# Six-sublayer modulated trunk: feed-forward, gated-recurrence and spatial-gating blocks

A Trainium2 kernel in raw Bass, and a series of changes to it. Each change is traced through the code, then its result is given.

The kernel runs six residual sublayers over 256 tokens, kept in SBUF as `xres`, with one hand-written instruction stream per engine. SP streams weight units into the eight slots of `w_raw`, ACT and DVE split each into `w_hi` and `w_lo`, and PE forms each product with them as three matmuls into PSUM banks. Pool loads the modulation weights after the first set into `ada_raw`, DVE adds them into `ada_acc`, and `sum_mod` on PE reduces them to the current sublayer's gate and the next one's scale and shift. `turn_x` transposes the normalised tokens, `modulated` and `h_part` apply scale and shift, and `x_add` adds each gated output back to `xres`. All order between engines comes from counted semaphores such as `lo_done`, `x_turned`, `cols_summed` and `x_new`.

## The inputs

The reference program's inputs, by name, type and shape:

~~~text
x: float32 [1, 256, 1024]
c: float32 [1, 1024]
ada_w: float32 [2, 1024, 9216]
ada_b: float32 [2, 9216]
norm_pre: float32 [2, 3, 1024]
norm_post: float32 [2, 3, 1024]
ffn_w_in: float32 [2, 2, 1024, 5632]
ffn_w_out: float32 [2, 2, 2816, 1024]
rg_w_in: float32 [1, 1024, 2048]
rg_conv_w: float32 [1, 4, 1024]
rg_conv_b: float32 [1, 1024]
rg_w_a: float32 [1, 8, 128, 128]
rg_b_a: float32 [1, 1024]
rg_w_x: float32 [1, 8, 128, 128]
rg_b_x: float32 [1, 1024]
rg_lambda: float32 [1, 1024]
rg_w_out: float32 [1, 1024, 1024]
gm_w_in: float32 [1, 1024, 4096]
gm_ln_g: float32 [1, 2048]
gm_ln_b: float32 [1, 2048]
gm_w_s: float32 [1, 8, 128, 128]
gm_b_s: float32 [1, 8, 128]
gm_w_out: float32 [1, 2048, 1024]
~~~

## The kernel

This version passes the check below. Parts that the changes do not touch are left out, as marked.

~~~python
from contextlib import ExitStack
import concourse.bass as bass
from concourse import mybir
ALU = mybir.AluOpType
ACT = mybir.ActivationFunctionType
F32 = mybir.dt.float32
F32R = mybir.dt.float32r
P = 128
EPS = 1e-6
def trunk(nc, x, c, ada_w, ada_b, norm_pre, norm_post, ffn_w_in, ffn_w_out,
          rg_w_in, rg_conv_w, rg_conv_b, rg_w_a, rg_b_a, rg_w_x, rg_b_x,
          rg_lambda, rg_w_out, gm_w_in, gm_ln_g, gm_ln_b, gm_w_s, gm_b_s,
          gm_w_out, out):
    _, SEQ, D = x.shape
    TOKS = SEQ // P
    KD = D // P
    D_FF = ffn_w_out.shape[2]
    KF = D_FF // P
    HEADS, CONV = rg_w_a.shape[1], rg_conv_w.shape[1]
    D_G = gm_w_out.shape[1]
    GROUPS = gm_w_s.shape[1]
    GD = D_G // GROUPS
    DEPTH = ada_w.shape[0]
    N_SUB = 3
    NSUBL = DEPTH * N_SUB
    assert (TOKS, KD, KF % 2, CONV, HEADS, GROUPS, NSUBL) == (2, 8, 0, 4, KD, 8, 6)
    UNIT = 1024
    HALF = 512
    SLOTS = 8
    ROUND = 4
    HEAD = 2
    APART = 6
    TAIL = SLOTS
    TURN_AT = 4
    assert HEAD * ROUND == SLOTS
    subs = []
    units = in_rounds = silus = mixed = pairs = zpairs = 0
    for i in range(NSUBL):
        l, j = divmod(i, N_SUB)
        kind = "ffn" if j != 1 else ("rg" if l % 2 == 0 else "gm")
        kz = {"ffn": KF, "rg": KD, "gm": D_G // P}[kind]
        rounds = {"ffn": D_FF // (HALF // 2), "rg": 2 * D // HALF, "gm": 2 * D_G // HALF}[kind]
        n_pairs = {"ffn": KF // 2, "rg": KD, "gm": kz // 2}[kind]
        subs.append(dict(i=i, l=l, j=j, kind=kind, kz=kz, rounds=rounds, res=1.0 if j == 1 else 0.5,
                         ub=units, rb=in_rounds, sb=silus, mb=mixed, tb=pairs, zb=zpairs))
        subs[-1]["feeds_mixer"] = kind == "ffn" and j == 0
        units += rounds * ROUND + kz
        in_rounds += rounds
        silus += rounds if kind == "ffn" else 0
        mixed += 0 if kind == "ffn" else TOKS * rounds
        pairs += n_pairs
        zpairs += kz // 2
    RG, GM = subs[1], subs[4]
    def out_base(s):
        return s["ub"] + s["rounds"] * ROUND
    def y_bank(s, t):
        if t == 1:
            return 6
        return 2 if (s["rounds"] - 1) % 2 == 0 else 0
    def mod_bank(s):
        return 2 - y_bank(s, 0)
    def cols_bank(m):
        return 4 if m >= 1 else 0
    def turn_bank(n, t):
        return 6 if (n, t) == (0, 1) else 4
    AHEAD = 4
    NEXT_AT = {KF - 12: 0, KF - 8: 1, KF - 4: 2, KF - 1: 3}
    assert len(NEXT_AT) == AHEAD
    MOD_AT = {"ffn": 4, "rg": 7, "gm": 6}
    X_TURN_AT = {"ffn": KF - 4, "rg": KD - 4, "gm": D_G // P - 4}
    ada_v = ada_w.rearrange("l (p k) (b c) -> l k b p c", p=P, c=D)
    adab_v = ada_b.rearrange("l (b c) -> l b c", c=D)
    ffn_in_v = ffn_w_in.rearrange("l s (p k) (g n c) -> l s n p (k g) c", p=P, g=2, c=HALF // 2)
    ffn_out_v = ffn_w_out.rearrange("l s (k p) n -> l s k p n", p=P)
    rg_in_v = rg_w_in.rearrange("l (p k) (n c) -> l n p k c", p=P, c=HALF)
    gm_in_v = gm_w_in.rearrange("l (p k) (n c) -> l n p k c", p=P, c=HALF)
    rg_out_v = rg_w_out.rearrange("l (k p) n -> l k p n", p=P)
    gm_out_v = gm_w_out.rearrange("l (k p) n -> l k p n", p=P)
    ROW_CW = 0
    ROW_CB = ROW_CW + CONV * KD
    ROW_BA, ROW_BX, ROW_LAM, ROW_BS = ROW_CB + KD, ROW_CB + 2 * KD, ROW_CB + 3 * KD, ROW_CB + 4 * KD
    ROWS = ROW_BS + GROUPS
    ctx = ExitStack()
    with ctx:
        def sb(name, shape, dt=F32):
            return ctx.enter_context(nc.sbuf_tensor(name, shape, dt))
        def under(name, shape):
            with nc.sbuf_tensor(name, shape, F32) as t:
                return t
        def sem(name):
            return ctx.enter_context(nc.semaphore(name))
        xres = sb("xres", [P, TOKS, D])
        h_hi = sb("h_hi", [P, KD, SEQ], F32R)
        h_lo = sb("h_lo", [P, KD, SEQ], F32R)
        z_hi_f32 = under("z_hi_f32", [P, KF, SEQ])
        z_hi = sb("z_hi", [P, KF, SEQ], F32R)
        z_lo_f32 = under("z_lo_f32", [P, KF, SEQ])
        z_lo = sb("z_lo", [P, KF, SEQ], F32R)
        w_hi = sb("w_hi", [P, SLOTS, UNIT], F32R)
        w_raw = under("w_raw", [P, SLOTS, UNIT])
# ... lines 101 to 103 left out
        gate_sc = sb("gate_sc", [P, D])
        stage = sb("stage", [P, 2, TOKS, HALF])
        MIX = max(HEADS * (SEQ + CONV - 1) + 2 * HEADS * SEQ, 2 * TOKS * D_G)
        mix = sb("mix", [P, MIX])
        squares = sb("squares", [P, HALF], mybir.dt.bfloat16)
        pre_g = sb("pre_g", [P, NSUBL, KD])
        prm = sb("prm", [P, ROWS])
        ident = sb("ident", [P, P])
# ... lines 112 to 128 left out
        HS = HEADS * SEQ
# ... lines 130 to 132 left out
        rg_a2 = mix[:, o0 + 2 * HS:o0 + 2 * HS + HS // 2].rearrange("p (h t) -> p h t", h=HEADS // 2)
        gm_v = mix[:, 0:TOKS * D_G].rearrange("p (t n) -> p t n", t=TOKS)
        gm_lg = mix[:, TOKS * D_G:(TOKS + 1) * D_G]
        gm_lb = mix[:, (TOKS + 1) * D_G:(TOKS + 2) * D_G]
        y_gated = stage[:, 0, :, :]
        xn_stage = stage[:, 0, :, :].rearrange("p a b -> p (a b)")
        h_stage = stage[:, 1, :, :].rearrange("p a (k t) -> p (a k) t", t=P)
        prm_rows = z_hi_f32[0:ROWS, KF - 1, 0:P]
        gate_w = z_lo_f32[:, KD:2 * KD, :].rearrange("p (g h) (a e) -> p g (h a) e", g=2, a=2)
        gate_t = z_hi_f32[:, KD:2 * KD, :]
        KG = D_G // P
        ws_rows = z_hi_f32[:, KG:KG + 4, :].rearrange("p g (a t) -> p (g a) t", a=2)
        ws_t = z_lo_f32[:, KG:KG + 4, :].rearrange("p g (a t) -> p (g a) t", a=2)
        LAND = 8
        land = mix[:, 0:LAND * D].rearrange("p (s c) -> p s c", s=LAND)
        def pair_of(z, n, it=0, per=0):
            return z[:].rearrange("p (n k) t -> p n k t", k=2)[:, it * per + n]
        ps = ctx.enter_context(nc.psum_tensor("ps", [P, 8, HALF], F32))
# ... lines 151 to 193 left out
        sp_done, sp_read = sem("sp_done"), sem("sp_read")
        out_landed = sem("out_landed")
        block = ctx.enter_context(nc.Block())
        @block.sync
        def _(sync):
            def unit(u, src, n=0, runs=1):
                s = u % SLOTS
                if u >= SLOTS:
                    sync.wait_ge(unit_used, u - SLOTS + 1 + n)
                d = w_raw[:, s, :]
                if runs > 1:
                    d = d.rearrange("p (k c) -> p k c", k=runs)
                sync.dma_start(d, src).then_inc(raw_landed[s], 16)
            def ffn_round(s, r, it=0, per=0):
                v = ffn_in_v[s["l"], s["j"] // 2]
                for q in range(ROUND):
                    unit(s["ub"] + r * ROUND + q, v[it * per + r, :, 4 * q:4 * q + 4, :],
                         n=it * (per * ROUND), runs=4)
            def mixer_round(s, r):
                v = (rg_in_v if s["kind"] == "rg" else gm_in_v)[s["l"] // 2]
                col = r if s["kind"] == "rg" else (r + s["rounds"] // 2) % s["rounds"]
                for q in range(ROUND):
                    unit(s["ub"] + r * ROUND + q, v[col, :, 2 * q:2 * q + 2, :], runs=2)
            sync.dma_start(c_in[:], c.rearrange("b (p k) -> p (b k)", p=P)).then_inc(c_landed, 16)
            for n in range(2 * KD):
                q, k = divmod(n, KD)
                if n >= LAND:
                    sync.wait_ge(land_added, n - LAND + 1)
                sync.dma_start(land[:, n % LAND, :], ada_v[0, k, 1 - q]).then_inc(land_full[n % LAND], 16)
            for s in subs:
                i, kind, R = s["i"], s["kind"], s["rounds"]
                if kind == "ffn":
                    for r in range(HEAD):
                        ffn_round(s, r)
                    with sync.Fori(0, (R - HEAD) // 2) as it:
                        ffn_round(s, HEAD, it, 2)
                        ffn_round(s, HEAD + 1, it, 2)
                    ffn_round(s, R - 1)
                else:
                    for r in range(R):
                        mixer_round(s, r)
                wv = {"ffn": ffn_out_v[s["l"], s["j"] // 2], "rg": rg_out_v[0], "gm": gm_out_v[0]}[kind]
                ob, loops = out_base(s), s["kz"] // SLOTS
                with sync.Fori(0, loops) as it:
                    for o in range(SLOTS):
                        unit(ob + o, wv[it * SLOTS + o], n=it * SLOTS)
                for o in range(loops * SLOTS, s["kz"]):
                    unit(ob + o, wv[o])
            for t in range(TOKS):
                for g in range(2):
                    cols = slice(g * HALF, (g + 1) * HALF)
                    sync.wait_ge(x_new, 4 * (NSUBL - 1) + 2 * t + g + 1)
                    sync.dma_start(out[0, t * P:(t + 1) * P, cols], xres[:, t, cols]).then_inc(out_landed, 16)
            sync.wait_ge(out_landed, 32 * TOKS)
        @block.gpsimd
        def _(pool):
            steps = [0]
            def link(ins):
                steps[0] += 1
                ins.then_inc(pool_step, 1)
                pool.wait_ge(pool_step, steps[0])
            def acc_init(m):
                lo, hi = (1, 3) if m == 0 else ((0, 1) if m == NSUBL else (0, 3))
                if m >= 1:
                    pool.wait_ge(cols_summed, m)
                nc.gpsimd.memset(ada_acc[:, lo:hi, :], 0.0).then_inc(acc_zero, 1)
                pool.wait_ge(acc_zero, m + 1)
                if m >= 1:
                    l, j = divmod(m - 1, N_SUB)
                    pool.dma_start(ada_acc[0:1, 0, :], adab_v[l, 3 * j + 2:3 * j + 3, :]).then_inc(acc_bias, 16)
                if m < NSUBL:
                    l, j = divmod(m, N_SUB)
                    pool.dma_start(ada_acc[0:1, 1:3, :], adab_v[l:l + 1, 3 * j:3 * j + 2, :]).then_inc(acc_bias, 16)
            def ada_load(i, k, it=0):
                l, j = divmod(i, N_SUB)
                l2, j2 = divmod(i + 1, N_SUB)
                blocks = [(l, 3 * j + 2)] + ([(l2, 3 * j2), (l2, 3 * j2 + 1)] if i + 1 < NSUBL else [])
                for q, (lq, b) in enumerate(blocks):
                    if k >= 1:
                        pool.wait_ge(ada_added, 3 * i * KD + len(blocks) * (k - 1) + q + 1 + it * len(blocks))
                    elif i >= 1:
                        pool.wait_ge(ada_added, 3 * (i * KD - 1) + q + 1)
                    pool.dma_start(ada_raw[:, q, :], ada_v[lq, it + k, b]).then_inc(ada_landed[q], 16)
            def next_set(i):
                if i < NSUBL:
                    ada_load(i, 0)
                    acc_init(i + 1)
            def inv_rms(q, wait, n, signal):
                pool.wait_ge(wait, n)
                link(nc.gpsimd.tensor_scalar(msq[:, q:q + 1], sumsq[:, q, 0:1], EPS, sumsq[:, q, 1:2],
                                             ALU.add, ALU.add))
                nc.gpsimd.tensor_tensor(rms[:, q:q + 1], msq[:, q:q + 1], neg_half[:], ALU.pow).then_inc(signal, 1)
            nc.gpsimd.memset(ada_acc[:, 1:3, :], 0.0).then_inc(acc_zero, 1)
            pool.wait_ge(acc_zero, 1)
            pool.dma_start(ada_acc[0:1, 1:3, :], adab_v[0:1, 0:2, :]).then_inc(acc_bias, 16)
            link(nc.gpsimd.memset(ident[:], 0.0))
            nc.gpsimd.memset(ones[:], 1.0).then_inc(consts, 1)
            nc.gpsimd.memset(neg_half[:], -0.5).then_inc(consts, 1)
            nc.gpsimd.affine_select(out=ident[:], in_=ident[:], compare_op=ALU.not_equal, fill=1.0, base=0,
                                    pattern=[[-1, P]], channel_multiplier=1).then_inc(consts, 1)
            pool.wait_ge(consts, 3)
            for t in range(TOKS):
                inv_rms(2 + t, x_sq, 2 * t + 2, x_rms)
            acc_init(1)
            for s in subs:
                i = s["i"]
                if i >= 1:
                    pool.wait_ge(x_new, 4 * i)
                pool.dma_start(gate_sc[:], norm_post[s["l"], s["j"]].partition_broadcast(P)).then_inc(post_landed, 16)
                if s["kind"] == "rg":
                    nc.gpsimd.memset(xb_pad[:, :, 0:CONV - 1], 0.0).then_inc(pads, 1)
                    pool.dma_start(gate_w[:, 0], rg_w_a[0].rearrange("h d e -> d h e")).then_inc(gate_w_landed, 16)
                    pool.dma_start(gate_w[:, 1], rg_w_x[0].rearrange("h d e -> d h e")).then_inc(gate_w_landed, 16)
                if s["kind"] == "gm":
                    pool.dma_start(ws_rows, gm_w_s[0].rearrange("g t s -> t g s")).then_inc(ws_landed, 16)
                first = AHEAD if i > 0 and subs[i - 1]["feeds_mixer"] else 1
                if i == 0:
                    ada_load(i, 0)
                if s["kind"] == "gm":
                    ada_load(i, first)
                    ada_load(i, first + 1)
                    pool.dma_start(gm_lg, gm_ln_g[0].partition_broadcast(P)).then_inc(ln_landed, 16)
                    pool.dma_start(gm_lb, gm_ln_b[0].partition_broadcast(P)).then_inc(ln_landed, 16)
                    ada_load(i, first + 2)
                else:
                    with pool.Fori(0, KD - first) as it:
                        ada_load(i, first, it)
                if s["kind"] == "gm":
                    pool.wait_ge(ws_copied, 2)
                    nc.gpsimd.affine_select(out=ws_t, in_=ws_t, compare_op=ALU.is_ge, fill=0.0, base=0,
                                            pattern=[[0, GROUPS], [1, P]], channel_multiplier=-1).then_inc(ws_masked, 1)
                    for t in range(TOKS):
                        pool.wait_ge(ln_var, t + 1)
                        link(nc.gpsimd.tensor_scalar(ln_ve[:, t:t + 1], ln_mv[:, t, 1:2], EPS, None, ALU.add))
                        nc.gpsimd.tensor_tensor(ln_r[:, t:t + 1], ln_ve[:, t:t + 1], neg_half[:],
                                                ALU.pow).then_inc(ln_rstd, 1)
                    ada_load(i, first + 3)
                if s["kind"] != "rg":
                    next_set(i + 1)
                if s["feeds_mixer"]:
                    for k in range(1, AHEAD):
                        ada_load(i + 1, k)
                for t in range(TOKS):
                    inv_rms(t, y_sq, 4 * i + 2 * t + 2, y_rms)
                    if i + 1 < NSUBL:
                        inv_rms(2 + t, x_sq, 4 * (i + 1) + 2 * t + 2, x_rms)
                if s["kind"] == "rg":
                    next_set(i + 1)
        @block.scalar
        def _(act):
            def hi(u, n=0):
                s = u % SLOTS
                act.wait_ge(raw_landed[s], 16 * (u // SLOTS + 1) + n * (16 // SLOTS))
                nc.scalar.activation(w_hi[:, s, :], w_raw[:, s, :], ACT.Copy).then_inc(hi_done, 1)
            def round_ready(s, r, t, it=0, per=0):
                if t == 0:
                    act.wait_ge(in_ready, s["rb"] + r + 1 + it * per)
                else:
                    act.wait_ge(unit_used, s["ub"] + (r + 1) * ROUND + it * (per * ROUND))
            def silu(s, r, t, it=0, per=0):
                round_ready(s, r, t, it, per)
                p = r % 2
                nc.scalar.activation(stage[:, p, t, 0:HALF // 2], ps[:, 2 * p + t, 0:HALF // 2],
                                     ACT.Silu).then_inc(silu_done, 1)
            def pair_hi(s, n, it=0, per=0):
                act.wait_ge(pair_done, s["tb"] + n + 1 + it * per)
                b = 4 + n % 2
                src = ps[:, b, :].rearrange("p (k t) -> p k t", k=2)
                nc.scalar.activation(pair_of(z_hi, n, it, per), src, ACT.Copy).then_inc(zhi_done, 1)
            before = []
            def mean_square(src, q, g, signal, n):
                if before:
                    act.wait_ge(*before[-1])
                before[:] = [(signal, n)]
                nc.scalar.activation(squares[:], src, ACT.Square, scale=float(D) ** -0.5,
                                     accum_out=sumsq[:, q, g:g + 1]).then_inc(signal, 1)
# ... lines 370 to 378 left out
            def x_square(n, t):
                if n == 0:
                    act.wait_ge(x_landed, 16)
                for g in range(2):
                    if n >= 1:
                        act.wait_ge(x_new, 4 * (n - 1) + 2 * t + g + 1)
                    mean_square(xres[:, t, g * HALF:(g + 1) * HALF], 2 + t, g, x_sq, 4 * n + 2 * t + g + 1)
            def h_part(n, t):
                act.wait_ge(x_turned, 2 * (2 * n + t) + 2)
# ... lines 388 to 394 left out
                for g in range(2):
                    act.wait_ge(h_full[g], 2 * n + t + 1)
                    nc.scalar.activation(h_hi[:, 4 * g:4 * g + 4, t * P:(t + 1) * P], h_stage[:, 4 * g:4 * g + 4, :],
                                         ACT.Copy).then_inc(hhi_done, 1)
            act.dma_start(xres[:], x[0].rearrange("(t p) d -> p t d", p=P)).then_inc(x_landed, 16)
            act.dma_start(pre_g[:], norm_pre.rearrange("l j (p k) -> p (l j) k", p=P)).then_inc(pre_landed, 16)
            for row, src in ((ROW_CW, rg_conv_w.rearrange("l w (k p) -> (l w k) p", p=P)),
# ... lines 402 to 448 left out
                    def stage_round(r, f):
                        for t in range(TOKS):
                            round_ready(s, r, t)
                            nc.scalar.activation(stage[:, r % 2, t, :], ps[:, 2 * (r % 2) + t, :],
                                                 f).then_inc(mix_staged, 1)
# ... lines 454 to 464 left out
                    def gate_tanh(h):
                        act.wait_ge(gates_done, h + 1)
                        b = 6 + h % 2
                        nc.scalar.activation(rg_a[:, h, :], ps[:, b, 0:SEQ], ACT.Tanh, scale=0.5,
                                             bias=sp[:, HBA, h:h + 1]).then_inc(tr_done, 1)
                        nc.scalar.activation(gate_t[:, h, :], ps[:, b, SEQ:2 * SEQ], ACT.Tanh, scale=0.5,
                                             bias=sp[:, HBX, h:h + 1]).then_inc(gates_read, 1)
                    def decay(h):
                        act.wait_ge(tr_done, h + 1)
                        nc.scalar.activation(rg_m[:, h, :], rg_a[:, h, :], ACT.Tanh, scale=sp[:, SP_P, h:h + 1],
                                             bias=sp[:, SP_P, h:h + 1]).then_inc(tan_done, 1)
                        act.wait_ge(tan_done, h + 1)
                        nc.scalar.activation(rg_a[:, h, :], rg_a[:, h, :], ACT.Exp, scale=sp[:, SP_N, h:h + 1],
                                             bias=sp[:, SP_N, h:h + 1]).then_inc(exp_done, 1)
# ... lines 479 to 510 left out
                    def gelu_v(r):
                        for t in range(TOKS):
                            round_ready(s, r, t)
                            nc.scalar.activation(gm_v[:, t, r * HALF:(r + 1) * HALF], ps[:, 2 * (r % 2) + t, :],
                                                 ACT.Gelu_apprx_tanh).then_inc(mix_staged, 1)
                    def gelu_u(r):
                        for t in range(TOKS):
                            round_ready(s, r, t)
                            nc.scalar.activation(stage[:, r % 2, t, :], ps[:, 2 * (r % 2) + t, :],
                                                 ACT.Gelu_apprx_tanh).then_inc(mix_staged, 1)
                    def hi4(r, pairs_at=None):
                        for q in range(4):
                            if q == 3 and pairs_at is not None:
                                pair_hi(s, pairs_at)
                                pair_hi(s, pairs_at + 1)
                            hi(ub + 4 * r + 4 + q)
# ... lines 527 to 574 left out
        def _(dve):
            steps = [0]
            def link(ins):
                steps[0] += 1
                ins.then_inc(dve_step, 1)
                dve.wait_ge(dve_step, steps[0])
            def lo(u, n=0):
                s = u % SLOTS
                dve.wait_ge(hi_done, u + 1 + n)
                nc.vector.tensor_tensor(w_lo[:, s, :], w_raw[:, s, :], w_hi[:, s, :].bitcast(F32),
                                        ALU.subtract).then_inc(lo_done, 1)
            def ada(i, k, it=0):
                n = 3 if i + 1 < NSUBL else 1
                if k == 0:
                    dve.wait_ge(acc_bias, 16 * (1 + 2 * i + (2 if i + 1 < NSUBL else 1)))
                for q in range(n):
                    dve.wait_ge(ada_landed[q], 16 * (i * KD + k + 1) + it * 16)
# ... lines 592 to 596 left out
            def gate_up(s, r, t, it=0, per=0):
                dve.wait_ge(silu_done, 2 * (s["sb"] + r) + t + 1 + it * (2 * per))
                p = r % 2
                nc.vector.tensor_tensor(stage[:, p, t, HALF // 2:], ps[:, 2 * p + t, HALF // 2:],
                                        stage[:, p, t, 0:HALF // 2], ALU.mult).then_inc(z_staged, 1)
            def pair_lo(s, n, it=0, per=0):
                dve.wait_ge(zhi_done, s["zb"] + n + 1 + it * per)
                src = ps[:, 4 + n % 2, :].rearrange("p (k t) -> p k t", k=2)
                nc.vector.tensor_tensor(pair_of(z_lo, n, it, per), src, pair_of(z_hi, n, it, per).bitcast(F32),
                                        ALU.subtract).then_inc(z_ready, 1)
            def y_gate(s, t):
# ... lines 608 to 610 left out
                else:
# ... lines 612 to 614 left out
                    else:
                        dve.wait_ge(x_new, 4 * s["i"] + 2)
                for g in (1, 0):
                    if g == 0:
                        dve.wait_ge(y_sq, 4 * s["i"] + 2 * t + 1)
                    nc.vector.tensor_tensor(y_gated[:, g, :], ps[:, y_bank(s, t) + g, :],
                                            gate_sc[:, g * HALF:(g + 1) * HALF], ALU.mult).then_inc(y_scaled, 1)
            def x_add(s, t):
                dve.wait_ge(y_rms, 2 * s["i"] + t + 1)
                dve.wait_ge(y_scaled, 4 * s["i"] + 2 * t + 2)
                for g in range(2):
                    xg = xres[:, t, g * HALF:(g + 1) * HALF]
                    nc.vector.scalar_tensor_tensor(out=xg, in0=y_gated[:, g, :], scalar=rms[:, t:t + 1], in1=xg,
                                                   op0=ALU.mult, op1=ALU.add).then_inc(x_new, 1)
            def normed(n, t):
                dve.wait_ge(x_rms, 2 * n + t + 1)
                if n == 0 and t == 1:
                    dve.wait_ge(x_turned, 2)
                nc.vector.tensor_scalar(xn_stage, xres[:, t, :], rms[:, 2 + t:3 + t], None,
                                        ALU.mult).then_inc(x_normed, 1)
            def modulated(n, t):
                dve.wait_ge(x_turned, 2 * (2 * n + t) + 1)
                dve.wait_ge(mod_set, n + 1)
                if (n, t) == (0, 1):
                    dve.wait_ge(h_ready, 2)
                for k in range(4):
                    last = nc.vector.tensor_scalar(h_stage[:, k, :], ps[:, turn_bank(n, t), k * P:(k + 1) * P],
                                                   mod_a[:, k:k + 1], mod_b[:, k:k + 1], ALU.mult, ALU.add)
                last.then_inc(h_full[0], 1)
            def h_lo_halves(n, t):
                for g in range(2):
                    dve.wait_ge(hhi_done, 2 * (2 * n + t) + g + 1)
                    sl = (slice(None), slice(4 * g, 4 * g + 4), slice(t * P, (t + 1) * P))
                    nc.vector.tensor_tensor(h_lo[sl], h_stage[:, 4 * g:4 * g + 4, :], h_hi[sl].bitcast(F32),
                                            ALU.subtract).then_inc(h_ready, 1)
            def take_gate(s):
                dve.wait_ge(gate_summed, s["i"] + 1)
                dve.wait_ge(post_landed, 16 * (s["i"] + 1))
                b = mod_bank(s)
                nc.vector.scalar_tensor_tensor(out=gate_sc[:].rearrange("p (a b) -> p a b", a=2),
                                               in0=ps[:, b:b + 2, :], scalar=float(s["res"]),
                                               in1=gate_sc[:].rearrange("p (a b) -> p a b", a=2),
                                               op0=ALU.mult, op1=ALU.mult).then_inc(gate_set, 1)
# ... lines 658 to 665 left out
            def take_mod(s):
                take_gate(s)
                if s["i"] + 1 < NSUBL:
                    take_columns(s["i"] + 1)
            dve.wait_ge(c_done, 1)
# ... lines 671 to 682 left out
                    dve.wait_ge(prm_turned, 1)
                    nc.vector.tensor_copy(prm[:], ps[:, 1, 0:ROWS]).then_inc(prm_done, 1)
                    dve.wait_ge(prm_done, 1)
                    lam = prm[:, ROW_LAM:ROW_LAM + KD]
                    link(nc.vector.tensor_scalar(sp[:, LAM_W, :], lam, -1.0, None, ALU.mult))
                    nc.vector.tensor_tensor(sp[:, LAM_T, :], lam, sp[:, LAM_W, :], ALU.max).then_inc(lam_abs, 1)
                    nc.vector.tensor_scalar(sp[:, HBA, :], prm[:, ROW_BA:ROW_BA + KD], 0.5, None, ALU.mult)
                    nc.vector.tensor_scalar(sp[:, HBX, :], prm[:, ROW_BX:ROW_BX + KD], 0.5, None, ALU.mult)
            lo(0)
            take_columns(0)
            modulated(0, 0)
            normed(0, 1)
            lo(1)
            h_lo_halves(0, 0)
            lo(2)
            modulated(0, 1)
            lo(3)
            h_lo_halves(0, 1)
            for u in range(4, SLOTS):
                lo(u)
            dve.wait_ge(lam_exp, 1)
            e, w, w2, q_, t_ = (sp[:, z, :] for z in (LAM_E, LAM_W, LAM_W2, LAM_Q, LAM_T))
            link(nc.vector.tensor_scalar(w2, e, 2.0, None, ALU.add))
            link(nc.vector.reciprocal(q_, w2))
            link(nc.vector.tensor_tensor(w, e, q_, ALU.mult))
            link(nc.vector.tensor_tensor(w2, w, w, ALU.mult))
            link(nc.vector.tensor_scalar(q_, w2, 1.0 / 15, None, ALU.mult))
            for d in (13, 11, 9, 7, 5, 3):
                link(nc.vector.scalar_tensor_tensor(out=q_, in0=q_, scalar=1.0 / d, in1=w2,
                                                    op0=ALU.add, op1=ALU.mult))
            link(nc.vector.scalar_tensor_tensor(out=w, in0=q_, scalar=1.0, in1=w, op0=ALU.add, op1=ALU.mult))
            link(nc.vector.tensor_scalar(t_, lam, -1.0, 0.0, ALU.mult, ALU.max))
# ... lines 715 to 717 left out
            for s in subs:
                i, kind, ub, ob, R = s["i"], s["kind"], s["ub"], out_base(s), s["rounds"]
                mod_taken = False
                if kind == "ffn":
                    gate_up(s, 0, 0)
                    ada(i, 0)
# ... lines 724 to 739 left out
                    for r in (R - 1, R):
                        for t in range(TOKS):
                            gate_up(s, r - 1, t)
                        for q in range(4):
                            if q == 3:
                                pair_lo(s, r - 1)
                            lo(ub + 4 * r + 4 + q)
                            if r == R and q == 0:
                                ada(i, 7)
                        if r < R:
                            ada(i, 6)
                    for o in range(8, s["kz"]):
                        lo(ob + o)
                        if o == 9:
                            take_mod(s)
                        if o in NEXT_AT and s["feeds_mixer"]:
                            ada(i + 1, NEXT_AT[o])
                elif kind == "rg":
                    def conv(heads):
                        dve.wait_ge(rg_pair_read, heads[-1] // 2 + 1)
# ... lines 760 to 769 left out
                    def gate_math(h):
                        hh = (slice(None), slice(h, h + 2), slice(None))
                        dve.wait_ge(gates_read, h + 2)
                        link(nc.vector.scalar_tensor_tensor(out=rg_x[hh], in0=gate_t[hh], scalar=1.0,
# ... lines 774 to 808 left out
                    def hs_gated(n):
                        dve.wait_ge(pair_done, s["tb"] + KD // 2 + n + 1)
                        nc.vector.tensor_tensor(rg_x[:, 2 * n:2 * n + 2, :], rg_m[:, 2 * n:2 * n + 2, :],
                                                ps[:, 4 + n, :].rearrange("p (k t) -> p k t", k=2),
                                                ALU.mult).then_inc(hs_done, 1)
                    def hs_lo(n):
                        pr = (slice(None), slice(2 * n, 2 * n + 2), slice(None))
                        dve.wait_ge(zhi_done, s["zb"] + n + 1)
                        nc.vector.tensor_tensor(z_lo[pr], rg_x[pr], z_hi[pr].bitcast(F32),
                                                ALU.subtract).then_inc(z_ready, 1)
# ... lines 819 to 833 left out
                else:
                    def v_stats(r):
                        for t in range(TOKS):
                            dve.wait_ge(mix_staged, s["mb"] + 2 * r + t + 1)
                            nc.vector.bn_stats(bn[:, t, r, :], gm_v[:, t, r * HALF:(r + 1) * HALF]).then_inc(v_normed, 1)
                    def u_gate(r):
                        if r == 4:
# ... lines 841 to 846 left out
                    def lo4(r, pairs_at=None):
                        for q in range(4):
                            if q == 3 and pairs_at is not None:
                                pair_lo(s, pairs_at)
                                pair_lo(s, pairs_at + 1)
                            lo(ub + 4 * r + 4 + q)
                    def layer_norm(t):
                        link(nc.vector.scalar_tensor_tensor(out=gm_v[:, t, :], in0=gm_v[:, t, :],
                                                            scalar=ln_mv[:, t, 0:1], in1=gm_lg,
                                                            op0=ALU.subtract, op1=ALU.mult))
                        dve.wait_ge(ln_rstd, t + 1)
                        nc.vector.scalar_tensor_tensor(out=gm_v[:, t, :], in0=gm_v[:, t, :], scalar=ln_r[:, t:t + 1],
                                                       in1=gm_lb, op0=ALU.mult, op1=ALU.add).then_inc(v_normed, 1)
# ... lines 860 to 904 left out
                nxt = ob + s["kz"]
                if kind == "rg":
                    take_gate(s)
                y_gate(s, 0)
                x_add(s, 0)
                if i + 1 < NSUBL:
                    normed(i + 1, 0)
                    if kind == "rg":
                        take_columns(i + 1)
                    lo(nxt)
# ... lines 915 to 932 left out
        def _(pe):
            def three(dst, hi_, lo_, whi, wlo, start, stop):
                nc.tensor.matmul(dst, hi_, whi, start=start, stop=False)
                nc.tensor.matmul(dst, hi_, wlo, start=False, stop=False)
                return nc.tensor.matmul(dst, lo_, whi, start=False, stop=stop)
            def in_unit(u, q, p, toks, n=0):
                if 0 in toks:
                    pe.wait_ge(lo_done, u + 1 + n)
                w = u % SLOTS
                for k in (2 * q, 2 * q + 1):
                    cols = slice((k % 2) * HALF, (k % 2 + 1) * HALF)
                    for t in toks:
                        tok = slice(t * P, (t + 1) * P)
                        last = three(ps[:, 2 * p + t, :], h_hi[:, k, tok], h_lo[:, k, tok],
                                     w_hi[:, w, cols], w_lo[:, w, cols], k == 0, k == KD - 1)
                        if t == 0 and k == KD - 1:
                            last.then_inc(in_ready, 1)
                if 1 in toks:
                    last.then_inc(unit_used, 1)
            def head(s, first_turn):
                for toks, ns in (((0,), range(APART)), ((1,), range(APART)), ((0, 1), range(APART, HEAD * ROUND))):
                    for n in ns:
                        r, q = divmod(n, ROUND)
                        if s["i"] > 0 and toks == (0,) and n == TURN_AT:
                            turn_x(s["i"], 1)
                        if n in (0, 2):
                            pe.wait_ge(h_ready, 2 * (2 * s["i"] + toks[0]) + n // 2 + 1)
                        if n == HEAD * ROUND - 1:
                            first_turn()
                        in_unit(s["ub"] + n, q, r, toks)
            def turn(n, p, col0, bank=None):
                bank = 4 + n % 2 if bank is None else bank
                for t in range(TOKS):
                    for m in range(2):
                        last = nc.tensor.transpose(ps[:, bank, m * SEQ + t * P:m * SEQ + (t + 1) * P],
                                                   stage[:, p, t, col0 + m * P:col0 + (m + 1) * P], ident[:])
                last.then_inc(pair_done, 1)
            def turn_ffn(s, r, it=0, per=0):
                pe.wait_ge(z_staged, 2 * (s["sb"] + r) + 2 + it * (2 * per))
                turn(r, r % 2, HALF // 2)
            def out_unit(s, o, toks):
                u = out_base(s) + o
                if 0 in toks:
                    pe.wait_ge(lo_done, u + 1)
                    if o % 2 == 0:
                        pe.wait_ge(z_ready, s["zb"] + o // 2 + 1)
                w = u % SLOTS
                for t in toks:
                    tok = slice(t * P, (t + 1) * P)
                    for g in range(2):
                        cols = slice(g * HALF, (g + 1) * HALF)
                        last = three(ps[:, y_bank(s, t) + g, :], z_hi[:, o, tok], z_lo[:, o, tok],
                                     w_hi[:, w, cols], w_lo[:, w, cols], o == 0, o == s["kz"] - 1)
                    if t == 0 and o == s["kz"] - 1:
                        last.then_inc(y_ready, 1)
                if 1 in toks:
                    last.then_inc(unit_used, 1)
            def sum_columns(m, q):
                for k in range(KD):
                    last = nc.tensor.matmul(ps[:, cols_bank(m), (q - 1) * KD + k:(q - 1) * KD + k + 1],
                                            ada_acc[:, q, k:D:KD], ones[:, 0:1], start=True, stop=True)
                return last
            def sum_mod(m, s):
                pe.wait_ge(ada_added, 3 * KD * m if m < NSUBL else 3 * KD * (m - 1) + KD)
                for g in range(2):
                    last = nc.tensor.matmul(ps[:, mod_bank(s) + g, :], ones[:], ada_acc[:, 0, g * HALF:(g + 1) * HALF],
                                            start=True, stop=True)
                last.then_inc(gate_summed, 1)
                if m < NSUBL:
                    pe.wait_ge(z_ready, s["zb"] + s["kz"] // 2)
                    for q in (1, 2):
                        last = sum_columns(m, q)
                    last.then_inc(cols_summed, 1)
            def turn_x(n, t):
                pe.wait_ge(x_normed, 2 * n + t + 1)
                if n >= 1:
                    if t == 0:
                        pe.wait_ge(mod_set, n + 1)
                    for g in range(2):
                        pe.wait_ge(h_full[g], 2 * n + t)
                for g in range(2):
                    for k in range(4):
                        last = nc.tensor.transpose(ps[:, turn_bank(n, t) + g, k * P:(k + 1) * P],
                                                   xn_stage[:, 4 * g + k:D:KD], ident[:])
                    last.then_inc(x_turned, 1)
            pe.wait_ge(consts, 3)
            pe.wait_ge(prm_landed, 16 * 6)
            nc.tensor.transpose(ps[:, 1, 0:ROWS], prm_rows, ident[0:ROWS, 0:ROWS]).then_inc(prm_turned, 1)
            turn_x(0, 0)
            pe.wait_ge(land_added, KD)
            sum_columns(0, 2)
            pe.wait_ge(land_added, 2 * KD)
            sum_columns(0, 1).then_inc(cols_summed, 1)
            turn_x(0, 1)
            for s in subs:
                i, kind, ub, R = s["i"], s["kind"], s["ub"], s["rounds"]
                extra = {}
                if kind == "ffn":
                    head(s, lambda: turn_ffn(s, 0))
                    with pe.Fori(0, (R - HEAD) // 2) as it:
                        for r in (2, 3):
                            for q in range(ROUND):
                                if q == 3:
                                    turn_ffn(s, r - 1, it, 2)
                                in_unit(ub + 4 * r + q, q, r % 2, (0, 1), n=it * 8)
                    for q in range(ROUND):
                        if q == 3:
                            turn_ffn(s, R - 2)
                        in_unit(ub + 4 * (R - 1) + q, q, (R - 1) % 2, (0, 1))
                    extra[1] = lambda: turn_ffn(s, R - 1)
                elif kind == "rg":
                    def rg_turn(r):
                        pe.wait_ge(mix_staged, s["mb"] + 2 * r + 2)
                        for m in range(2):
                            n = 2 * r + m
                            if n >= 2:
                                pe.wait_ge(rg_pair_read, min(n - 1, KD // 2))
                            turn(n, r % 2, m * 2 * P, 4 + n % (2 if r < 2 else 4))
# ... lines 1051 to 1075 left out
                    def turn_ws():
                        pe.wait_ge(ws_landed, 16)
                        for g in range(GROUPS):
                            last = nc.tensor.transpose(ps[:, 6 + g // 4, (g % 4) * P:(g % 4 + 1) * P],
                                                       ws_rows[:, g, :], ident[:])
                            if g % 4 == 3:
                                last.then_inc(ws_turned, 1)
                    def gm_turn(r):
                        pe.wait_ge(u_staged, 2 * (r - 4) + 2)
                        for m in range(2):
                            n = 2 * (r - 4) + m
                            if n >= 2:
                                pe.wait_ge(z_ready, s["zb"] + n - 1)
                            turn(n, r % 2, m * 2 * P)
# ... lines 1090 to 1131 left out
_INS = ["x", "c", "ada_w", "ada_b", "norm_pre", "norm_post", "ffn_w_in", "ffn_w_out",
# ... lines 1133 to 1135 left out
def kernel(**inputs):
# ... lines 1137 to 1142 left out
    for name in _INS:
        a = _np.ascontiguousarray(inputs[name])
        arrays[f"in_{name}_dram"] = a
        args.append(nc.dram_tensor(f"in_{name}_dram", a.shape, _mybir.dt.from_np(a.dtype),
                                   kind="ExternalInput").ap())
    shape = arrays["in_x_dram"].shape
    args.append(nc.dram_tensor("out_0_dram", shape, _mybir.dt.float32, kind="ExternalOutput").ap())
# ... lines 1150 to 1153 left out
~~~

## The check

Each version is built for the chip and then run in the instruction-level simulator with its race detector on. The run must end, and the outputs must be finite and agree with the reference within bounds. A version can fail by a data race (a PSUM bank conflict among them), a semaphore race, a deadlock, NaN or inf, wrong values, a read of memory that it has not written, or a refusal by the build. The simulator fills memory that was never written with NaN and refuses most reads of bytes that still belong to an earlier tile.

## Change 1, to the kernel above

This one passes the check and is taken as given; a later change starts from it.

~~~diff
--- before.py
+++ after.py
@@ -240,11 +240,9 @@
                 for o in range(loops * SLOTS, s["kz"]):
                     unit(ob + o, wv[o])
             for t in range(TOKS):
-                for g in range(2):
-                    cols = slice(g * HALF, (g + 1) * HALF)
-                    sync.wait_ge(x_new, 4 * (NSUBL - 1) + 2 * t + g + 1)
-                    sync.dma_start(out[0, t * P:(t + 1) * P, cols], xres[:, t, cols]).then_inc(out_landed, 16)
-            sync.wait_ge(out_landed, 32 * TOKS)
+                sync.wait_ge(x_new, 4 * (NSUBL - 1) + 2 * t + 2)
+                sync.dma_start(out[0, t * P:(t + 1) * P, :], xres[:, t, :]).then_inc(out_landed, 16)
+            sync.wait_ge(out_landed, 16 * TOKS)
         @block.gpsimd
         def _(pool):
             steps = [0]
~~~

## Change 2, on top of change 1

This one passes the check and is taken as given; later changes start from it.

~~~diff
--- before.py
+++ after.py
@@ -66,8 +66,8 @@
     AHEAD = 4
     NEXT_AT = {KF - 12: 0, KF - 8: 1, KF - 4: 2, KF - 1: 3}
     assert len(NEXT_AT) == AHEAD
-    MOD_AT = {"ffn": 4, "rg": 7, "gm": 6}
-    X_TURN_AT = {"ffn": KF - 4, "rg": KD - 4, "gm": D_G // P - 4}
+    MOD_AT = {"ffn": 4, "rg": 7, "gm": 7}
+    X_TURN_AT = {"ffn": KF - 4, "rg": KD - 2, "gm": D_G // P - 4}
     ada_v = ada_w.rearrange("l (p k) (b c) -> l k b p c", p=P, c=D)
     adab_v = ada_b.rearrange("l (b c) -> l b c", c=D)
     ffn_in_v = ffn_w_in.rearrange("l s (p k) (g n c) -> l s n p (k g) c", p=P, g=2, c=HALF // 2)
@@ -272,10 +272,6 @@
                     elif i >= 1:
                         pool.wait_ge(ada_added, 3 * (i * KD - 1) + q + 1)
                     pool.dma_start(ada_raw[:, q, :], ada_v[lq, it + k, b]).then_inc(ada_landed[q], 16)
-            def next_set(i):
-                if i < NSUBL:
-                    ada_load(i, 0)
-                    acc_init(i + 1)
             def inv_rms(q, wait, n, signal):
                 pool.wait_ge(wait, n)
                 link(nc.gpsimd.tensor_scalar(msq[:, q:q + 1], sumsq[:, q, 0:1], EPS, sumsq[:, q, 1:2],
@@ -305,7 +301,7 @@
                 if s["kind"] == "gm":
                     pool.dma_start(ws_rows, gm_w_s[0].rearrange("g t s -> t g s")).then_inc(ws_landed, 16)
                 first = AHEAD if i > 0 and subs[i - 1]["feeds_mixer"] else 1
-                if i == 0:
+                if first == 1:
                     ada_load(i, 0)
                 if s["kind"] == "gm":
                     ada_load(i, first)
@@ -326,8 +322,10 @@
                         nc.gpsimd.tensor_tensor(ln_r[:, t:t + 1], ln_ve[:, t:t + 1], neg_half[:],
                                                 ALU.pow).then_inc(ln_rstd, 1)
                     ada_load(i, first + 3)
-                if s["kind"] != "rg":
-                    next_set(i + 1)
+                if s["feeds_mixer"]:
+                    ada_load(i + 1, 0)
+                if i + 2 <= NSUBL and s["kind"] != "rg":
+                    acc_init(i + 2)
                 if s["feeds_mixer"]:
                     for k in range(1, AHEAD):
                         ada_load(i + 1, k)
@@ -336,7 +334,7 @@
                     if i + 1 < NSUBL:
                         inv_rms(2 + t, x_sq, 4 * (i + 1) + 2 * t + 2, x_rms)
                 if s["kind"] == "rg":
-                    next_set(i + 1)
+                    acc_init(i + 2)
         @block.scalar
         def _(act):
             def hi(u, n=0):
@@ -693,8 +691,8 @@
             lo(1)
             h_lo_halves(0, 0)
             lo(2)
+            lo(3)
             modulated(0, 1)
-            lo(3)
             h_lo_halves(0, 1)
             for u in range(4, SLOTS):
                 lo(u)
@@ -951,7 +949,7 @@
                 for toks, ns in (((0,), range(APART)), ((1,), range(APART)), ((0, 1), range(APART, HEAD * ROUND))):
                     for n in ns:
                         r, q = divmod(n, ROUND)
-                        if s["i"] > 0 and toks == (0,) and n == TURN_AT:
+                        if toks == (0,) and n == TURN_AT:
                             turn_x(s["i"], 1)
                         if n in (0, 2):
                             pe.wait_ge(h_ready, 2 * (2 * s["i"] + toks[0]) + n // 2 + 1)
@@ -1021,7 +1019,6 @@
             sum_columns(0, 2)
             pe.wait_ge(land_added, 2 * KD)
             sum_columns(0, 1).then_inc(cols_summed, 1)
-            turn_x(0, 1)
             for s in subs:
                 i, kind, ub, R = s["i"], s["kind"], s["ub"], s["rounds"]
                 extra = {}
~~~

## Change 3, on top of change 2

~~~diff
--- before.py
+++ after.py
@@ -240,9 +240,11 @@
                 for o in range(loops * SLOTS, s["kz"]):
                     unit(ob + o, wv[o])
             for t in range(TOKS):
-                sync.wait_ge(x_new, 4 * (NSUBL - 1) + 2 * t + 2)
-                sync.dma_start(out[0, t * P:(t + 1) * P, :], xres[:, t, :]).then_inc(out_landed, 16)
-            sync.wait_ge(out_landed, 16 * TOKS)
+                for g in range(2):
+                    cols = slice(g * HALF, (g + 1) * HALF)
+                    sync.wait_ge(x_new, 4 * (NSUBL - 1) + 2 * t + g + 1)
+                    sync.dma_start(out[0, t * P:(t + 1) * P, cols], xres[:, t, cols]).then_inc(out_landed, 16)
+            sync.wait_ge(out_landed, 32 * TOKS)
         @block.gpsimd
         def _(pool):
             steps = [0]
@@ -324,7 +326,7 @@
                     ada_load(i, first + 3)
                 if s["feeds_mixer"]:
                     ada_load(i + 1, 0)
-                if i + 2 <= NSUBL and s["kind"] != "rg":
+                if i + 2 <= NSUBL:
                     acc_init(i + 2)
                 if s["feeds_mixer"]:
                     for k in range(1, AHEAD):
@@ -333,8 +335,6 @@
                     inv_rms(t, y_sq, 4 * i + 2 * t + 2, y_rms)
                     if i + 1 < NSUBL:
                         inv_rms(2 + t, x_sq, 4 * (i + 1) + 2 * t + 2, x_rms)
-                if s["kind"] == "rg":
-                    acc_init(i + 2)
         @block.scalar
         def _(act):
             def hi(u, n=0):
@@ -691,8 +691,8 @@
             lo(1)
             h_lo_halves(0, 0)
             lo(2)
+            modulated(0, 1)
             lo(3)
-            modulated(0, 1)
             h_lo_halves(0, 1)
             for u in range(4, SLOTS):
                 lo(u)
@@ -949,7 +949,7 @@
                 for toks, ns in (((0,), range(APART)), ((1,), range(APART)), ((0, 1), range(APART, HEAD * ROUND))):
                     for n in ns:
                         r, q = divmod(n, ROUND)
-                        if toks == (0,) and n == TURN_AT:
+                        if s["i"] > 0 and toks == (0,) and n == TURN_AT:
                             turn_x(s["i"], 1)
                         if n in (0, 2):
                             pe.wait_ge(h_ready, 2 * (2 * s["i"] + toks[0]) + n // 2 + 1)
@@ -1019,6 +1019,7 @@
             sum_columns(0, 2)
             pe.wait_ge(land_added, 2 * KD)
             sum_columns(0, 1).then_inc(cols_summed, 1)
+            turn_x(0, 1)
             for s in subs:
                 i, kind, ub, R = s["i"], s["kind"], s["ub"], s["rounds"]
                 extra = {}
~~~

The change restores half-width output DMAs and the early `turn_x(0, 1)` with `modulated(0, 1)` before `lo(3)`, and issues the rg sublayer's `acc_init` before its `inv_rms` calls. Two things are to be checked: whether the `cols_summed` value that `acc_init` awaits is reached without `y_rms` or `x_rms`, and whether `turn_x(0, 1)` runs exactly once, before anything that depends on `modulated(0, 1)`.

In the rg sublayer `i` is 1, so the moved call is `acc_init(3)`, waiting for `cols_summed` >= 3. `sum_columns(0, 1)` gives 1 and each `sum_mod` with `m < NSUBL` one more, so the third comes from `sum_mod(2, s)`. It waits on `ada_added` >= 48, whose loads all stand before the moved line, and on `z_ready` >= `zb` + 4, which `out_unit` also needs at `o` = 6, before the output is complete. DVE's first use of `y_rms`, `x_add(s, 0)`, and of the new `x_rms`, `normed(2, 0)`, stand behind `take_gate(s)`, which waits for `gate_summed` from that same `sum_mod`. The third increment lies upstream of both.

`turn_x(0, 1)` stands once in the prologue, and `s["i"] > 0` keeps `head` from issuing it again. It needs `x_normed` >= 2 from `normed(0, 1)`, ahead of `lo(1)`, and lifts `x_turned` to 4. `modulated(0, 1)` waits for 3. PE first needs its product at `h_ready` >= 3 in `head`, after the prologue.

The four half-width stores await 21 to 24 on `x_new` and bring `out_landed` to 64, which is `32 * TOKS`.

Verdict: it passes the check.

Result: the version passed the check.

## Change 4, on top of change 2

~~~diff
--- before.py
+++ after.py
@@ -324,7 +324,7 @@
                     ada_load(i, first + 3)
                 if s["feeds_mixer"]:
                     ada_load(i + 1, 0)
-                if i + 2 <= NSUBL and s["kind"] != "rg":
+                if i + 2 <= NSUBL:
                     acc_init(i + 2)
                 if s["feeds_mixer"]:
                     for k in range(1, AHEAD):
@@ -333,8 +333,6 @@
                     inv_rms(t, y_sq, 4 * i + 2 * t + 2, y_rms)
                     if i + 1 < NSUBL:
                         inv_rms(2 + t, x_sq, 4 * (i + 1) + 2 * t + 2, x_rms)
-                if s["kind"] == "rg":
-                    acc_init(i + 2)
         @block.scalar
         def _(act):
             def hi(u, n=0):
@@ -949,7 +947,7 @@
                 for toks, ns in (((0,), range(APART)), ((1,), range(APART)), ((0, 1), range(APART, HEAD * ROUND))):
                     for n in ns:
                         r, q = divmod(n, ROUND)
-                        if toks == (0,) and n == TURN_AT:
+                        if s["i"] > 0 and toks == (0,) and n == TURN_AT:
                             turn_x(s["i"], 1)
                         if n in (0, 2):
                             pe.wait_ge(h_ready, 2 * (2 * s["i"] + toks[0]) + n // 2 + 1)
@@ -1019,6 +1017,7 @@
             sum_columns(0, 2)
             pe.wait_ge(land_added, 2 * KD)
             sum_columns(0, 1).then_inc(cols_summed, 1)
+            turn_x(0, 1)
             for s in subs:
                 i, kind, ub, R = s["i"], s["kind"], s["ub"], s["rounds"]
                 extra = {}
~~~

The change moves the rg sublayer's `acc_init` ahead of its `inv_rms` calls and returns `turn_x(0, 1)` to the PE prologue, leaving `lo(3)` before `modulated(0, 1)`. Two things are to be checked: whether PE reaches `sum_mod` in the rg sublayer without a result of those `inv_rms` calls, and whether DVE's order of `lo(3)` and `modulated(0, 1)` suits PE's new order.

On Pool the moved line is `acc_init(3)`, held by `cols_summed` >= 3, the increment at the end of `sum_mod(2, s)`. The results of the `inv_rms` calls now behind it reach DVE through `x_add(s, 0)`, which waits on `y_rms`, and `normed(2, 0)`, which waits on `x_rms`. DVE issues `take_gate(s)` before both, and `take_gate` waits for `gate_summed` >= 2 from that `sum_mod`. Its `ada_added` >= 48 rests on `ada_load(1, 0)` to `(1, 7)`, all ahead of the moved line. Its `z_ready` >= `zb` + 4 is what `out_unit` needs at `o` = 6, before the sum to be squared is whole. So `sum_mod` needs none of those results.

In the prologue `turn_x(0, 1)` waits for `x_normed` >= 2. `normed(0, 1)` stands before `lo(1)` and `h_lo_halves(0, 0)`, while `head` opens with `h_ready` >= 1 from the latter, so no matmul of `head` is needed. `x_turned` becomes 4. DVE then issues `lo(2)` and `lo(3)`, serving `lo_done` 3 and 4, and `modulated(0, 1)` waits for a 3 that the PE prologue raises without them. Its bank 6 is outside banks 0 to 4 that this `head` writes.

Verdict: it passes the check.

Result: the version passed the check.

## Change 5, on top of change 2

~~~diff
--- before.py
+++ after.py
@@ -324,7 +324,7 @@
                     ada_load(i, first + 3)
                 if s["feeds_mixer"]:
                     ada_load(i + 1, 0)
-                if i + 2 <= NSUBL and s["kind"] != "rg":
+                if i + 2 <= NSUBL:
                     acc_init(i + 2)
                 if s["feeds_mixer"]:
                     for k in range(1, AHEAD):
@@ -333,8 +333,6 @@
                     inv_rms(t, y_sq, 4 * i + 2 * t + 2, y_rms)
                     if i + 1 < NSUBL:
                         inv_rms(2 + t, x_sq, 4 * (i + 1) + 2 * t + 2, x_rms)
-                if s["kind"] == "rg":
-                    acc_init(i + 2)
         @block.scalar
         def _(act):
             def hi(u, n=0):
@@ -691,8 +689,8 @@
             lo(1)
             h_lo_halves(0, 0)
             lo(2)
+            modulated(0, 1)
             lo(3)
-            modulated(0, 1)
             h_lo_halves(0, 1)
             for u in range(4, SLOTS):
                 lo(u)
@@ -949,7 +947,7 @@
                 for toks, ns in (((0,), range(APART)), ((1,), range(APART)), ((0, 1), range(APART, HEAD * ROUND))):
                     for n in ns:
                         r, q = divmod(n, ROUND)
-                        if toks == (0,) and n == TURN_AT:
+                        if s["i"] > 0 and toks == (0,) and n == TURN_AT:
                             turn_x(s["i"], 1)
                         if n in (0, 2):
                             pe.wait_ge(h_ready, 2 * (2 * s["i"] + toks[0]) + n // 2 + 1)
@@ -1019,6 +1017,7 @@
             sum_columns(0, 2)
             pe.wait_ge(land_added, 2 * KD)
             sum_columns(0, 1).then_inc(cols_summed, 1)
+            turn_x(0, 1)
             for s in subs:
                 i, kind, ub, R = s["i"], s["kind"], s["ub"], s["rounds"]
                 extra = {}
~~~

The change moves the rg sublayer's `acc_init` before its `inv_rms` calls, returns `turn_x(0, 1)` to the PE prologue, and puts `modulated(0, 1)` before `lo(3)`. Two things are to be checked: whether `x_turned` reaches the count `modulated(0, 1)` awaits without needing `lo(3)`, and whether `cols_summed` reaches the count `acc_init` awaits without needing the later `inv_rms` calls.

`turn_x(0, 0)` leaves `x_turned` at 2, and the restored prologue call adds 2 more. `turn_x(0, 1)` has one wait, `x_normed` >= 2, because the `n >= 1` branch is skipped. `normed(0, 1)` supplies that count before `lo(1)` in DVE's order, itself waiting for `x_turned` >= 2 and for an `x_rms` that Pool raises in its own prologue. `modulated(0, 1)` then asks for 3 on `x_turned`, 1 on `mod_set` and 2 on `h_ready`, the last two from `take_columns(0)` and `h_lo_halves(0, 0)` ahead of it. `lo(3)` follows it and serves PE's `lo_done` >= 4 at `n` = 3. The `s["i"] > 0` guard prevents a second transpose.

The moved `acc_init(3)` waits for `cols_summed` >= 3, raised by `sum_mod(2, s)` after `ada_added` >= 48 and `z_ready` >= `zb` + 4. All loads for `i` = 1 precede it on Pool. `x_add(s, 0)` and `normed(2, 0)`, which use the later `inv_rms` results, stand behind `take_gate(s)` and so behind this `sum_mod`'s `gate_summed`. Its `z_ready` count is already needed by `out_unit` at `o` = 6. No wait runs back to Pool's later lines.

Verdict: it passes the check.

Result: the version passed the check.

## Change 6, on top of change 2

~~~diff
--- before.py
+++ after.py
@@ -949,7 +949,7 @@
                 for toks, ns in (((0,), range(APART)), ((1,), range(APART)), ((0, 1), range(APART, HEAD * ROUND))):
                     for n in ns:
                         r, q = divmod(n, ROUND)
-                        if toks == (0,) and n == TURN_AT:
+                        if s["i"] > 0 and toks == (0,) and n == TURN_AT:
                             turn_x(s["i"], 1)
                         if n in (0, 2):
                             pe.wait_ge(h_ready, 2 * (2 * s["i"] + toks[0]) + n // 2 + 1)
~~~

The change makes `head` call `turn_x(s["i"], 1)` only for sublayers after the first, and alters nothing else. Two things are to be checked: whether `turn_x(0, 1)` is still issued somewhere on PE, and whether `x_turned` reaches the counts that `modulated(0, 1)` and later waits on it require.

The PE prologue of the version it starts from contains `turn_x(0, 0)` and no `turn_x(0, 1)`. Token block 1 of the first sublayer is transposed only in `head`, at `toks == (0,)` and `n == TURN_AT`. The new test `s["i"] > 0` is false for `s["i"]` = 0, so that call is not emitted. `head` is the first work of the sublayer loop, and every other `turn_x` call lies behind this first `head` on PE.

`turn_x(0, 0)` leaves `x_turned` at 2. `modulated(0, 1)` on DVE waits for `2 * (2 * 0 + 1) + 1`, which is 3, and `h_part(0, 1)` on ACT waits for 4. DVE has issued `lo(0)` to `lo(3)` by then, so PE passes `n` = 0 to 3 and at `n` = 4 waits for `lo_done` >= 5. `lo(4)` belongs to `for u in range(4, SLOTS)`, behind `modulated(0, 1)` and `h_lo_halves(0, 1)`.

DVE therefore waits for a third `x_turned` that only PE work behind `n` = 4 could give, and PE waits at `n` = 4 for a `lo(4)` that DVE cannot issue. The circle closes at 2 of 3 and 4 of 5.

Verdict: it deadlocks.

Result: the version deadlocked.

~~~text
DeadlockException: Deadlock detected!
simulate(): machine quiescent with 40 timeline(s) still parked — deadlock:
  core 0 I-1612: parked on SemWait { wait: SyncWait { sync_type: semaphore, id: 128, ant_name: Some("x_turned"), wait_mode: sem_ge_imm, wait_value: Some(4), wait_reg: None }, receive_overhead_ns: 4 }
  core 0 I-2887: parked on SemWait { wait: SyncWait { sync_type: semaphore, id: 128, ant_name: Some("x_turned"), wait_mode: sem_ge_imm, wait_value: Some(3), wait_reg: None }, receive_overhead_ns: 11 }
  core 0 I-4607: parked on DeviceAcquire { device: Engine { engine: PE, component: WAIT_STAGE }, role: OTHER, parts: DeviceParts { mask: 65535, mode: 0 } }
[cut]
~~~

## Change 7, on top of change 2

~~~diff
--- before.py
+++ after.py
@@ -324,7 +324,7 @@
                     ada_load(i, first + 3)
                 if s["feeds_mixer"]:
                     ada_load(i + 1, 0)
-                if i + 2 <= NSUBL and s["kind"] != "rg":
+                if i + 2 <= NSUBL:
                     acc_init(i + 2)
                 if s["feeds_mixer"]:
                     for k in range(1, AHEAD):
@@ -691,8 +691,8 @@
             lo(1)
             h_lo_halves(0, 0)
             lo(2)
+            modulated(0, 1)
             lo(3)
-            modulated(0, 1)
             h_lo_halves(0, 1)
             for u in range(4, SLOTS):
                 lo(u)
~~~

The change drops the rg exclusion from the `acc_init(i + 2)` call ahead of `inv_rms` and puts `modulated(0, 1)` before `lo(3)`. Two things are to be checked: whether each `acc_init` index runs exactly once, so that `acc_zero` and `acc_bias` match their waits, and whether `turn_x(0, 1)` in `head` can be reached by PE before DVE has issued `lo(3)`.

For `i` = 1 the call ahead of `inv_rms` now issues `acc_init(3)`, and `if s["kind"] == "rg":` after `inv_rms` still issues `acc_init(i + 2)`, again index 3. The second call's `pool.wait_ge(acc_zero, m + 1)` asks for 4, which the first call has already reached, so its bias DMAs are not held behind its own memset. This is a fault, yet Pool enters that iteration only past `pool.wait_ge(x_new, 4 * i)`, when the first sublayer has finished.

`turn_x(0, 1)` is in `head` at `n` = 4 of the `(0,)` pass, after `in_unit` for `n` = 0 to 3. The last of these waits for `lo_done` >= 4, which `lo(3)` supplies. DVE now issues `lo(0)`, `lo(1)`, `lo(2)` and then `modulated(0, 1)`, which waits for `x_turned` >= 3. Only `turn_x(0, 0)` has run, so the count is 2.

DVE holds `lo(3)` behind the third `x_turned`. PE holds `turn_x(0, 1)`, the next source of it, behind a fourth `lo_done`, and the count there is 3. ACT's `h_part(0, 1)` needs 4 on `x_turned` and cannot help. The circle closes in the first `head`, before the doubled index is met.

Verdict: it deadlocks.

Result: the version deadlocked.

~~~text
DeadlockException: Deadlock detected!
simulate(): machine quiescent with 40 timeline(s) still parked — deadlock:
  core 0 I-1617: parked on SemWait { wait: SyncWait { sync_type: semaphore, id: 128, ant_name: Some("x_turned"), wait_mode: sem_ge_imm, wait_value: Some(4), wait_reg: None }, receive_overhead_ns: 4 }
  core 0 I-2890: parked on SemWait { wait: SyncWait { sync_type: semaphore, id: 128, ant_name: Some("x_turned"), wait_mode: sem_ge_imm, wait_value: Some(3), wait_reg: None }, receive_overhead_ns: 11 }
  core 0 I-4605: parked on DeviceAcquire { device: Engine { engine: PE, component: WAIT_STAGE }, role: OTHER, parts: DeviceParts { mask: 65535, mode: 0 } }
[cut]
~~~
